# A change to a kernel

A Trainium2 kernel in Tile for eight cores. Each change is traced through the code before it is run; then its result is given, and at the end why.

## The inputs

From the reference program:

~~~python
D_MODEL = 2048
BATCH = 1
SEQ = 512
DEPTH = 1
HEAD_DIM = 128
MIX_WIDTH = D_MODEL
N_RET_HEADS = MIX_WIDTH // HEAD_DIM // 2
N_DIFF_HEADS = MIX_WIDTH // HEAD_DIM // 2
RET_DK = HEAD_DIM
RET_DV = HEAD_DIM
RET_WIDTH = N_RET_HEADS * RET_DV
DIFF_DQK = HEAD_DIM // 2
DIFF_DV = HEAD_DIM
DIFF_WIDTH = N_DIFF_HEADS * DIFF_DV
D_FF = 4 * D_MODEL
RET_CHUNK = 128
Q_BLOCK = 128
ROPE_THETA = 500000.0
RET_THETA = 10000.0
DIFF_ROT_DIM = DIFF_DQK // 4
NORM_EPS = 1e-6
GN_EPS = 1e-5
IN_SPLITS = (RET_WIDTH, RET_WIDTH, RET_WIDTH, RET_WIDTH,
             N_DIFF_HEADS * 2 * DIFF_DQK, N_DIFF_HEADS * 2 * DIFF_DQK, DIFF_WIDTH)
IN_WIDTH = sum(IN_SPLITS)
kernel_name = "hybrid_retention_diffattn_block"
_drawn_inputs = setup_float32
def setup_float32(seed: int = 0) -> dict:
    key = jax.random.key(0)
    ks = jax.random.split(key, 18)
    f32 = jnp.float32
    x = jax.random.normal(ks[0], (BATCH, SEQ, D_MODEL), f32)
    c = jax.random.normal(ks[1], (BATCH, D_MODEL), f32)
    w_ada = jax.random.normal(ks[2], (DEPTH, D_MODEL, 6 * D_MODEL), f32) * (0.5 * D_MODEL ** -0.5)
    b_ada = jax.random.normal(ks[3], (DEPTH, 6 * D_MODEL), f32) * 0.02
    norm1_w = 1.0 + 0.05 * jax.random.normal(ks[4], (DEPTH, D_MODEL), f32)
    norm2_w = 1.0 + 0.05 * jax.random.normal(ks[5], (DEPTH, D_MODEL), f32)
    w_in = jax.random.normal(ks[6], (DEPTH, D_MODEL, IN_WIDTH), f32) * D_MODEL ** -0.5
    ret_gn_w = 1.0 + 0.05 * jax.random.normal(ks[7], (DEPTH, RET_WIDTH), f32)
    diff_lq1 = 0.1 * jax.random.normal(ks[8], (DEPTH, DIFF_DQK), f32)
    diff_lk1 = 0.1 * jax.random.normal(ks[9], (DEPTH, DIFF_DQK), f32)
    diff_lq2 = 0.1 * jax.random.normal(ks[10], (DEPTH, DIFF_DQK), f32)
    diff_lk2 = 0.1 * jax.random.normal(ks[11], (DEPTH, DIFF_DQK), f32)
    diff_subln_w = 1.0 + 0.05 * jax.random.normal(ks[12], (DEPTH, DIFF_WIDTH), f32)
    w_out = jax.random.normal(ks[13], (DEPTH, MIX_WIDTH, D_MODEL), f32) * MIX_WIDTH ** -0.5
    w_mlp1 = jax.random.normal(ks[14], (DEPTH, D_MODEL, D_FF), f32) * D_MODEL ** -0.5
    w_mlp2 = jax.random.normal(ks[15], (DEPTH, D_FF, D_MODEL), f32) * D_FF ** -0.5
    final_norm_w = 1.0 + 0.05 * jax.random.normal(ks[16], (D_MODEL,), f32)
    return {"x": x, "c": c, "w_ada": w_ada, "b_ada": b_ada, "norm1_w": norm1_w,
            "norm2_w": norm2_w, "w_in": w_in, "ret_gn_w": ret_gn_w,
            "diff_lq1": diff_lq1, "diff_lk1": diff_lk1, "diff_lq2": diff_lq2,
            "diff_lk2": diff_lk2, "diff_subln_w": diff_subln_w, "w_out": w_out,
            "w_mlp1": w_mlp1, "w_mlp2": w_mlp2, "final_norm_w": final_norm_w}
def setup_float32(seed=0):
    import zlib
    import numpy as np
    out = dict(_drawn_inputs(seed))
    spreads = {}
    factors = {'norm1_w': 3.733,
     'ret_gn_w': 8.0,
     'diff_lq1': 5.977,
     'diff_lk1': 64.0,
     'diff_lq2': 64.0,
     'diff_subln_w': 32.2,
     'norm2_w': 8.0,
     'diff_lk2': 8.0}
    for name, (base, spread) in spreads.items():
        noise = np.random.default_rng([zlib.crc32(name.encode()), seed]).standard_normal(out[name].shape)
        drawn = base * np.exp(spread * noise) if base else spread * noise
        out[name] = __import__('jax').numpy.asarray(drawn.astype(out[name].dtype))
    for name, factor in factors.items():
        out[name] = (out[name] * factor).astype(out[name].dtype)
    return out
def setup_inputs():
    return {k: jnp.asarray(v).astype(jnp.bfloat16) for k, v in setup_float32(0).items()}
~~~

## The kernel

This version passes the check below. Parts that the changes do not touch are left out, as marked.

~~~python
import math
import ml_dtypes
import numpy as np
import concourse.bass as bass
from concourse import mybir
BF = mybir.dt.bfloat16
F32 = mybir.dt.float32
ALU = mybir.AluOpType
ACTF = mybir.ActivationFunctionType
AX = mybir.AxisListType
CORES = [list(range(8))]
ALL = ("core_a", "core_b", "hbm")
D = 2048
T = 512
KT = 16
def input_shard_spec():
    return {
        "c": (None, ALL),
        "w_ada": (None, ALL, None),
        "ret_gn_w": (None, ALL),
        "diff_subln_w": (None, ALL),
        "w_mlp1": (None, None, ALL),
        "w_mlp2": (None, ALL, None),
    }
def _tables():
    p = np.arange(128)
    ident = np.eye(128, dtype=np.float64)
    perm_r = np.zeros((128, 128))
    for m in range(64):
        perm_r[m + 64, m] = -1.0
        perm_r[m, m + 64] = 1.0
    perm_d = np.zeros((128, 128))
    for c in range(2):
        for m in range(8):
            perm_d[64 * c + m + 8, 64 * c + m] = -1.0
            perm_d[64 * c + m, 64 * c + m + 8] = 1.0
    mask = np.where(p[None, :] > p[:, None], -1e30, 0.0)
    pos = np.arange(T, dtype=np.float64)
    inv_r = 10000.0 ** (-np.arange(0, 128, 2, dtype=np.float64) / 128)
    ang_r = inv_r[p % 64][:, None] * pos[None, :]
    inv_d = 500000.0 ** (-np.arange(0, 16, 2, dtype=np.float64) / 16)
    ang_d = inv_d[p % 8][:, None] * pos[None, :]
    rot = ((p % 64) < 16)[:, None]
    cos_d = np.where(rot, np.cos(ang_d), 1.0)
    sin_d = np.where(rot, np.sin(ang_d), 0.0)
    sel = np.zeros((128, 64))
    for h in range(2):
        for q in range(128):
            sel[q, 32 * h + 16 * h + q % 16] = 1.0
    tab = np.concatenate(
        [perm_d, mask, cos_d, sin_d, sel, perm_r, np.cos(ang_r), np.sin(ang_r)], axis=1
    )
    jsum = (p[:, None] % 16 == p[None, :] % 16).astype(np.float32)
    gam = 1.0 - 2.0 ** (-5.0 - np.arange(8, dtype=np.float64))
    d = np.arange(T)[None, None, :] - p[None, :, None]
    dec = np.where(d >= 0, np.exp(np.maximum(d, 0) * np.log(gam)[:, None, None]), 0.0)
    dec = dec * 128.0 ** -0.5
    b = lambda a: a.astype(ml_dtypes.bfloat16)
    return b(ident), b(tab), jsum, b(dec.reshape(8 * 128, T))
class _Model:
    def __init__(self):
        self.t = {"pe": 8000.0, "dve": 8000.0, "act": 9000.0, "pool": 9000.0, "sp": 9500.0, "dma": 9900.0}
        self.ready, self.touched, self.free, self.rings, self.softs, self.psums = {}, {}, {}, {}, set(), set()
        self.end = self.now = 0.0
        self.cfg = (128, 128)
        self.freed, self.hold = set(), False
    def name(self, x):
        return x if isinstance(x, str) else getattr(x, "tensor", x).name
    def when(self, x):
        if isinstance(x, str) and x[0] == "#":
            return self.avail(x[-1], len(x) - 1)
        return self.ready.get(self.name(x), 1e12 if isinstance(x, str) else 0.0)
    def soft(self, tile):
        self.softs.add(self.name(tile[:]))
    def key(self, name):
        self.ready[name] = self.end
    def pick(self, tag, by=None):
        n = {"X": 4, "Y": 2, "Z": 2, "b1k": 10}[tag]
        ring = self.rings.setdefault(tag, [None] * n)
        ok = [i for i in range(n) if ring[i] is None or ring[i] in self.freed]
        assert ok, tag
        if by is not None:
            return max((i for i in ok if self.touched.get(ring[i], 0.0) <= by), key=lambda i: self.touched.get(ring[i], 0.0))
        return min(ok, key=lambda i: self.touched.get(ring[i], 0.0) if ring[i] else -1.0)
    def slot(self, tag, i, tile):
        nm = self.name(tile[:])
        if tag != "b1k":
            self.psums.add(nm)
        old = self.rings[tag][i]
        if old:
            self.free[nm] = self.touched.get(old, 0.0)
        self.rings[tag][i] = nm
    def done(self, tile):
        self.freed.add(self.name(tile[:]))
    def mark(self, name, tile):
        self.ready[name] = self.ready[self.name(tile[:])]
    def avail(self, tag, k):
        n = {"X": 4, "Y": 2, "Z": 2}[tag]
        ring = self.rings.setdefault(tag, [None] * n)
        t = sorted((self.touched.get(r, 0.0) if r else 0.0) for r in ring if r is None or r in self.freed)
        return t[k - 1] if len(t) >= k else 1e12
    def est(self, need):
        if isinstance(need, list):
            return max([self.t["pe"]] + [self.when(k) for k in need]), "pe"
        if need[0] == "ctl":
            return max([self.now] + [self.when(k) for k in need[1]]), "ctl"
        which, method, a, k = need
        if which == "any":
            sa, sd = self.start("act", a, k), self.start("dve", a, k) + 60
            return (sa, "act") if sa <= sd else (sd, "dve")
        return self.start(which, a, k), which
    def faster_act(self, dst, src):
        return self.est(("any", "copy", (dst, src), {}))[1] == "act"
    def io(self, args, kw):
        aps = [a for a in list(args) + list(kw.values()) if hasattr(a, "tensor")]
        outs = [kw["out"]] if "out" in kw else aps[:1]
        if "accum_out" in kw:
            outs = outs + [kw["accum_out"]]
        insn = [a for k, a in kw.items() if hasattr(a, "tensor") and k not in ("out", "accum_out")]
        pos = [a for a in args if hasattr(a, "tensor")]
        return aps, outs, (pos if "out" in kw else pos[1:]) + insn
    def start(self, which, args, kw):
        _, outs, insn = self.io(args, kw)
        start = self.t[which]
        for a in insn:
            nm = self.name(a)
            if nm not in self.softs:
                start = max(start, self.ready.get(nm, 0.0))
        for a in outs:
            start = max(start, self.free.get(self.name(a), 0.0))
        return start
    def exchange(self, dst, src, gather):
        start = max(self.t["pool"], self.when(src)) + 400
        self.t["pool"] = start
        n = _elems(src) * 2
        n = n * 8 * _bytes(src) / 2 if gather else n
        self.t["dma"] = max(start, self.t["dma"]) + n / 360.0
        self.ready[self.name(dst)] = self.t["dma"] + 320
    def engine(self, eng, which):
        return _Engine(self, eng, which)
    def op(self, which, method, args, kw):
        aps, outs, insn = self.io(args, kw)
        size = lambda a: _free(a)
        if method == "dma_start":
            self.t["sp" if which == "sp" else which] += 60
            self.t["sp"] = max(self.t["sp"], self.t["dma"] - 9000) + 400
            ap = kw["out"]
            n, run = _elems(ap), min(_run(ap), _run(kw["in_"])) * _bytes(ap)
            total = n * _bytes(ap)
            start = max(self.t["dma"], self.t["sp"])
            src = self.ready.get(self.name(kw["in_"]), 0.0)
            if src > start:
                self.ready[self.name(ap)] = self.end = src + 3000
                return
            self.t["dma"] = start + (12 + 0.0424 * run) * total / run / 16
            done = self.t["dma"] + 1500
            self.ready[self.name(ap)] = self.end = done
            return
        start = self.start(which, args, kw)
        slow = any(_bytes(a) == 4 or self.name(a) in self.psums for a in aps if size(a) > 8)
        n = max([size(a) for a in (outs[:1] if method not in ("tensor_reduce", "reduce_max", "bn_stats") else insn[:1])] or [1])
        lat = 150
        if which == "pe":
            n = size(insn[1]) if method == "matmul" else 128
            cost = max(24, n / 1.95)
            cfg = (insn[0].shape[0], insn[0].shape[1]) if method == "matmul" else (128, 128)
            if cfg[1] == 32:
                cost = 0.35 * cost
            if cfg[0] == 64:
                cost = 60 + 0.6 * cost
            if cfg != self.cfg:
                cost, self.cfg = cost + 90, cfg
            if method == "matmul" and _bytes(insn[1]) == 4:
                cost = max(70, 4 * cost)
            lat = 230
        elif which == "act":
            cost = 60 + n / 1.2 + (100 if "accum_out" in kw else 0) + (150 if len(insn) > 2 else 0)
        elif which == "pool":
            cost, lat = 660, 250
        else:
            rate = 1.0 if slow else {"tensor_tensor": 2.0, "tensor_scalar": 3.0, "tensor_copy": 2.0}.get(method, 1.0)
            cost = 68 + n / 0.96 / rate
        self.t[which] = start + cost
        fin = start + cost + lat
        self.end = fin
        for a in outs:
            self.ready[self.name(a)] = fin
        for a in aps:
            self.touched[self.name(a)] = max(self.touched.get(self.name(a), 0.0), fin)
def _free(a):
    n = 1
    for d in a.shape[1:]:
        n *= d
    return n
def _elems(a):
    return _free(a) * a.shape[0]
def _run(a):
    return a.shape[-1]
def _bytes(a):
    return 4 if a.dtype == F32 else 2
class _Engine:
    def __init__(self, model, eng, which):
        self._m, self._e, self._w = model, eng, which
        self.q = None if which == "queue" else _Later(self, which)
    def __getattr__(self, method):
        f = getattr(self._e, method)
        def call(*a, **k):
            self.last = r = f(*a, **k)
            self._m.op(self._w, method, a, k)
            return r
        return call
class _Later:
    def __init__(self, engine, which):
        self._e, self._w = engine, which
    def __getattr__(self, method):
        def call(*a, **k):
            yield (self._w, method, a, k)
            return getattr(self._e, method)(*a, **k)
        return call
def kernel(tc, ins, outs):
    import contextlib
    nc = tc.nc
    ident_np, tab_np, jsum_np, dec_np = _tables()
    const_d = nc.inline_tensor(np.concatenate([ident_np, jsum_np.astype(ident_np.dtype)], axis=1), name="constd")
    tab_d = nc.inline_tensor(tab_np, name="tabd")
    dec_d = nc.inline_tensor(dec_np, name="decd")
    pid = nc.sync.partition_id()
    x, out = ins["x"], outs[0]
    model = _Model()
    V, A, P, S = (model.engine(nc_, n) for nc_, n in ((nc.vector, "dve"), (nc.scalar, "act"), (nc.gpsimd, "pool"), (nc.sync, "sp")))
    PE = model.engine(nc.tensor, "pe")
    E = mybir.EngineType
    with contextlib.ExitStack() as st:
        cp = st.enter_context(tc.sbuf_pool(name="const", bufs=1))
        wp = st.enter_context(tc.sbuf_pool(name="wts", bufs=1))
        sp = st.enter_context(tc.sbuf_pool(name="work", bufs=2))
        pp = st.enter_context(tc.psum_pool(name="ps", bufs=1))
        def bank(name, tag, dt=F32, by=None):
            i = model.pick(tag, by)
            t = pp.tile([128, 512 if dt == F32 else 1024], dt, name=name, tag=f"{tag}{i}", bufs=1)
            model.slot(tag, i, t)
            return t
        done = model.done
        def small(name, n, dt=F32, bufs=2):
            return sp.tile([128, n], dt, name=name, tag=name, bufs=bufs)
        def buf():
            i = model.pick("b1k")
            t = sp.tile([128, 512], BF, name="b1k", tag=f"b1k{i}", bufs=1)
            model.slot("b1k", i, t)
            return t
        ada1_r = cp.tile([128, 8, 32], F32, name="ada1_r")
        ada2_r = cp.tile([128, 8, 16], F32, name="ada2_r")
        ada4_r = cp.tile([128, 8, 32], F32, name="ada4_r")
        ada3_r = cp.tile([128, 8, 16], F32, name="ada3_r")
        rs_r = [cp.tile([128, D], BF, name=f"rs_r{t}") for t in range(4)]
        xr = [cp.tile([128, 8, 512], BF, name=f"xr{g}") for g in range(2)]
        og = [xr[t // 2][:].rearrange("p r f -> p (r f)")[:, t % 2 * 2048 : t % 2 * 2048 + 2048] for t in range(4)]
        shared = [ada1_r, ada2_r, ada4_r, ada3_r, *rs_r, *xr]
        cc = st.enter_context(
            tc.collective(replica_groups=CORES, shared_outs=[t[:] for t in shared], sems=30)
        )
        st.enter_context(
            tc.manual_schedule(engines={E.PE, E.DVE, E.Activation, E.Pool, E.SP})
        )
        sems = list(cc.sems)
        nhalf = cp.tile([128, 4], F32, name="nhalf")
        V.memset(nhalf[:], -0.5)
        def rsqrt(dst, src, mul, eps):
            V.tensor_scalar(dst, src, mul, eps, ALU.mult, ALU.add)
            P.tensor_tensor(dst, dst, nhalf[:, 0 : dst.shape[1]], ALU.pow)
        def rsqrt_q(dst, src, mul, eps):
            yield from V.q.tensor_scalar(dst, src, mul, eps, ALU.mult, ALU.add)
            yield from P.q.tensor_tensor(dst, dst, nhalf[:, 0 : dst.shape[1]], ALU.pow)
        def mean_sq(sq, ps, eps=False):
            yield [sq]
            pj = ps[:, 508:509]
            if eps:
                mm(pj, jsum[:], epsd[:, 0:1], start=True, stop=False)
            mm(pj, jsum[:], sq[:], start=not eps, stop=True)
            return pj
        def copy_q(dst, src):
            yield ("any", "copy", (dst, src), {})
            if model.faster_act(dst, src):
                A.copy(dst, src)
            else:
                V.tensor_copy(dst, src)
        def exchange_q(dst, src, **pat):
            yield ("pool", "exchange", (dst, src), {})
            exchange(dst, src, **pat)
        def exchange(dst, src, **pat):
            s = sems.pop(0)
            inc = cc.remote_dma_broadcast_einops(dst, src, remote_sem=s, **pat)
            cc.wait_inc(s, inc, acquire=[dst])
            model.exchange(dst, src, "repeat" in pat)
        last = {}
        def mm(*a, **k):
            last["pe"] = PE.matmul(*a, **k)
            return last["pe"]
        def after(load, on):
            tc.add_manual_dep(
                load.ins,
                on.ins.name,
                mybir.DependencyInfo(mybir.DependencyClass.Sync, mybir.DependencyReason.DATA),
                reason="pace",
            )
        def drain(filler):
            while True:
                try:
                    next(filler)
                except StopIteration as e:
                    return e.value
        cT = cp.tile([128, 2], BF, name="cT")
        const = cp.tile([128, 256], BF, name="const")
        ident = const[:, 0:128]
        v1 = cp.tile([96, 128], BF, name="v1")
        v2 = cp.tile([34, 128], BF, name="v2")
        xo = cp.tile([128, 4, 256], BF, name="xo")
        def w8(name, *shape):
            return wp.tile([128, *shape], BF, name=name, tag="w8", bufs=9)
        wada = {}
        def load_ada(i, c, eng=S):
            if c == 0:
                wada[i] = w8(f"wada{i}", 2, D)
            model.soft(wada[i])
            d = eng.dma_start(
                out=wada[i][:, :, c * 1024 : (c + 1) * 1024],
                in_=ins["w_ada"][0, :, i * D + c * 1024 : i * D + (c + 1) * 1024].rearrange("(k p) n -> p k n", p=128),
            )
            model.key(f"wada{i}{c}")
            return d
        A.dma_start(out=cT[:], in_=ins["c"][0, :].rearrange("(k p) -> p k", p=128))
        A.dma_start(out=const[:], in_=const_d[:, :])
        load_ada(0, 0, A)
        for t in range(4):
            S.dma_start(
                out=xo[:, t, :],
                in_=x[0, bass.ds(pid * 16 + t * 128, 16), :].rearrange("q (a c) -> a q c", a=8),
            )
        load_ada(0, 1)
        load_ada(1, 0)
        load_ada(1, 1)
        S.dma_start(out=v2[0:16, :], in_=ins["norm1_w"][0, :].rearrange("(k p) -> k p", p=128))
        S.dma_start(out=v1[:], in_=ins["b_ada"][0, :].rearrange("(k p) -> k p", p=128))
        S.dma_start(out=v2[16:32, :], in_=ins["norm2_w"][0, :].rearrange("(k p) -> k p", p=128))
        S.dma_start(out=v2[32:33, :], in_=ins["ret_gn_w"][0:1, :])
        S.dma_start(out=v2[33:34, :], in_=ins["diff_subln_w"][0:1, :])
        cth = cp.tile([128, 2], F32, name="cth")
        A.activation(cth[:], cT[:], ACTF.Tanh, scale=0.5)
        cs2 = cp.tile([128, 2], F32, name="cs2")
        V.scalar_tensor_tensor(cs2[:], cth[:], 1.0, cT[:], ALU.add, ALU.mult)
        cs = cp.tile([128, 2], BF, name="cs")
        V.tensor_scalar(cs[:], cs2[:], 0.5, None, ALU.mult)
        jsum = cp.tile([128, 128], F32, name="jsum")
        V.tensor_scalar(jsum[:], const[:, 128:256], 1.0 / D, None, ALU.mult)
        epsd = cp.tile([128, 4], F32, name="epsd")
        V.memset(epsd[:], 1e-6 * D / 8)
        identf = cp.tile([128, 128], F32, name="identf")
        def kt_view(xs, t):
            return xs[:].rearrange("p (t a c q) -> p t c a q", c=2, t=2, q=16)[:, t]
        xs0 = [buf() for _ in range(2)]
        def xs_evac(t, eng):
            src = px[:, t * 256 : t * 256 + 256].rearrange("p (c a q) -> p c a q", c=2, q=16)
            return eng(kt_view(xs0[t // 2], t % 2), src)
        def xs0_start():
            xs_evac(0, V.tensor_copy)
            last["xs0"] = xs_evac(1, A.copy)
            exchange(xr[0][:], xs0[0][:], repeat="R p f -> S p R f")
        ssq = cp.tile([128, 4], F32, name="ssq")
        pj0 = bank("pj0", "X")
        rs0 = cp.tile([128, 4], F32, name="rs0")
        xn0 = [buf() for _ in range(2)]
        px = bank("px", "Z", BF)
        def own(g):
            ts = (2 * g, 2 * g + 1)
            g2 = slice(2 * g, 2 * g + 2)
            for t in ts:
                junk = small("junk", 256, BF, 4)
                if t % 2 == 0:
                    A.activation(junk[:], xo[:, t, :], ACTF.Square, accum_out=ssq[:, t : t + 1])
                else:
                    V.scalar_tensor_tensor(
                        junk[:], xo[:, t, :], 1.0, xo[:, t, :], ALU.mult, ALU.mult, accum_out=ssq[:, t : t + 1]
                    )
            mm(pj0[:, g2], jsum[:], ssq[:, g2], start=True, stop=True)
            rsqrt(rs0[:, g2], pj0[:, g2], 1.0, 1e-6)
        def own_t(g):
            ts = (2 * g, 2 * g + 1)
            for t in ts:
                V.tensor_scalar(
                    xn0[g][:, t % 2 * 256 : t % 2 * 256 + 256], xo[:, t, :], rs0[:, t : t + 1], None, ALU.mult
                )
            for t in ts:
                for c in range(2):
                    o = t % 2 * 256 + c * 128
                    PE.transpose(px[:, t * 256 + c * 128 : t * 256 + c * 128 + 128], xn0[g][:, o : o + 128], ident)
        own(0)
        own(1)
        own_t(0)
        xs0_start()
        win = {"d": [], "r": []}
        def load_win(kind, k0, n, on=None):
            lo, hi = (4, 7) if kind == "d" else (0, 4)
            if k0 % 8 == 0:
                win[kind].append(w8(f"win{kind}{k0}", 8, hi - lo, 128))
                model.soft(win[kind][-1])
            yield
            for g_ in range(lo, hi):
                d = S.dma_start(
                    out=win[kind][k0 // 8][:, k0 % 8 : k0 % 8 + n, g_ - lo, :],
                    in_=ins["w_in"][0, k0 * 128 : (k0 + n) * 128, bass.ds(pid * 128 + g_ * 1024, 128)].rearrange(
                        "(k p) n -> p k n", p=128
                    ),
                )
                for k in range(k0, k0 + n):
                    model.key(f"w{kind}{'qv'[g_ - lo >= 2]}{k}")
                if on is not None:
                    after(d, on)
                    on = None
                yield
        badat = cp.tile([128, 96], F32, name="badat")
        vec = cp.tile([128, 34], F32, name="vec")
        def ada_mm(chunks, name):
            pa = None
            for ci, i in enumerate(chunks):
                for t in range(16):
                    if t % 8 == 0:
                        yield [f"wada{i}{t // 8}", cs] + ([] if pa else ["#Z"])
                    if pa is None:
                        pa = bank(f"pa{name}", "Z")
                    for k in range(2):
                        mm(
                            pa[:, ci * 16 + t : ci * 16 + t + 1],
                            wada[i][:, k, t * 128 : (t + 1) * 128],
                            cs[:, k : k + 1],
                            start=(k == 0),
                            stop=(k == 1),
                        )
            n = 16 * len(chunks)
            part = cp.tile([128, n], F32, name=f"part{name}")
            last[f"part{name}"] = yield from V.q.tensor_copy(part[:], pa[:, 0:n])
            done(pa)
            last[f"partt{name}"] = part
        def ada_exchange(name, recv):
            yield from exchange_q(recv[:], last[f"partt{name}"][:], repeat="R p f -> S p R f")
        def ada_mod(name, recv, base):
            n = recv.shape[2]
            mod = cp.tile([128, n], F32, name=f"mod{name}")
            yield from V.q.tensor_reduce(mod[:], recv[:].rearrange("p r t -> p t r"), AX.X, ALU.add)
            yield from V.q.tensor_tensor(mod[:], mod[:], badat[:, base : base + n], ALU.add)
            return mod
        drain(ada_mm([0, 1], "1"))
        own_t(1)
        pv1 = bank("pv1", "X", BF)
        PE.transpose(pv1[:, 0:96], v1[:], ident[0:96, 0:96])
        PE.transpose(pv1[:, 128:162], v2[:], ident[0:34, 0:34])
        V.tensor_copy(badat[:], pv1[:, 0:96])
        V.tensor_copy(vec[:], pv1[:, 128:162])
        warm = bank("warm", "X")
        for _ in range(18):
            mm(warm[:, 0:256], const[:, 0:128], const[:, 0:256], start=True, stop=True)
        drain(ada_exchange("1", ada1_r))
        mod1 = drain(ada_mod("1", ada1_r, 0))
        for t_ in (pj0, px, pv1, warm):
            done(t_)
        sh1 = mod1[:, 0:16]
        a1 = cp.tile([128, 16], F32, name="a1")
        V.scalar_tensor_tensor(a1[:], mod1[:, 16:32], 1.0, vec[:, 0:16], ALU.add, ALU.mult)
        def pull(gen, n=100):
            for _ in range(n):
                if next(gen, gen) is gen:
                    break
        qkT = [wp.tile([128, 2, T], BF, name=f"qkT{h}") for h in range(2)]
        vtm = [wp.tile([128, 4, 128], BF, name=f"vtm{h}") for h in range(2)]
        sg = [wp.tile([128, 2, 128], BF, name=f"sg{g}") for g in range(2)]
        pqb, pvb = {}, {}
        hT = [wp.tile([128, KT, 256], BF, name=f"hT{g}", tag="h", bufs=2) for g in range(2)]
        def xkt(g, kt):
            return xr[g][:].rearrange("p R (t k q) -> p R t k q", t=2, q=16)[:, :, :, kt, :]
        def modulate(g, k0, k1):
            for kt in range(k0, k1):
                dst = hT[g][:, kt, :].rearrange("p (t R q) -> p R t q", t=2, q=16)
                src = xkt(g, kt)
                if g == 0 or kt % 3:
                    last["mod"] = V.tensor_scalar(dst, src, a1[:, kt : kt + 1], sh1[:, kt : kt + 1], ALU.mult, ALU.add)
                else:
                    A.activation(dst, src, ACTF.Identity, bias=sh1[:, kt : kt + 1], scale=a1[:, kt : kt + 1])
                model.key(f"h{g}{kt}")
        pull(load_win("d", 0, 4, last["part1"]))
        model.soft(hT[0])
        model.soft(hT[1])
        pull(load_win("d", 4, 4))
        xs_evac(2, A.copy)
        modulate(0, 0, 6)
        after(xs_evac(3, A.copy), last["mod"])
        exchange(xr[1][:], xs0[1][:], repeat="R p f -> S p R f")
        modulate(0, 6, 8)
        for k in range(8, KT, 4):
            pull(load_win("d", k, 4, last["mod"] if k == 8 else None))
        tabd = cp.tile([128, 1344], BF, name="tabd")
        tabr = cp.tile([128, 1152], BF, name="tabr")
        S.dma_start(out=tabd[:], in_=tab_d[:, 0:1344])
        perm_d, mask = tabd[:, 0:128], tabd[:, 128:256]
        perm_r = tabr[:, 0:128]
        sel = [tabd[:, 1280 + 32 * i : 1280 + 32 * (i + 1)] for i in range(2)]
        cos_t = {"d": tabd[:, 256:768], "r": tabr[:, 128:640]}
        sin_t = {"d": tabd[:, 768:1280], "r": tabr[:, 640:1152]}
        lqk = cp.tile([128, 4, 64], BF, name="lqk")
        for i, n in enumerate(("diff_lq1", "diff_lk1", "diff_lq2", "diff_lk2")):
            S.dma_start(out=lqk[:, i, :], in_=ins[n][0:1, :].broadcast_to([128, 64]))
        lr = [load_win("r", k, 8) for k in (0, 8)]
        for l in lr:
            pull(l, 3)
        S.dma_start(out=tabr[:], in_=tab_d[:, 1344:2496])
        dec = cp.tile([128, T], BF, name="dec")
        S.dma_start(out=dec[:], in_=dec_d[bass.ds(pid * 128, 128), :])
        for l in lr:
            pull(l)
        wout = wp.tile([128, 2, D], BF, name="wout")
        for h in range(2):
            S.dma_start(out=wout[:, h, :], in_=ins["w_out"][0, bass.ds(pid * 128 + h * 1024, 128), :])
        fw = cp.tile([128, 256], BF, name="fw")
        S.dma_start(
            out=fw[:],
            in_=ins["final_norm_w"][:].rearrange("(a c) -> a c", a=8).unsqueeze(1).broadcast_to([8, 16, 256]),
        )
        def qk_mm(kind, g, kt):
            if kt == 0:
                pqb[kind, g] = bank("pq", {"d0": "X", "d1": "Y", "r0": "Z", "r1": "Y"}[f"{kind}{g}"])
            for s in range(2):
                mm(
                    pqb[kind, g][:, s * 256 : s * 256 + 256],
                    win[kind][kt // 8][:, kt % 8, s, :],
                    hT[g][:, kt, :],
                    start=(kt == 0 and s == 0),
                    stop=(kt == KT - 1),
                    skip_group_check=True,
                )
        def v_mm(kind, g, kt):
            nv = 128 if kind == "d" else 256
            if kt == 0:
                pvb[kind, g] = bank("pvt", {"d0": "X", "d1": "Y", "r0": "Z", "r1": "Y"}[f"{kind}{g}"])
            for t in range(2):
                mm(
                    pvb[kind, g][:, t * nv : t * nv + nv],
                    hT[g][:, kt, t * 128 : t * 128 + 128],
                    win[kind][kt // 8][:, kt % 8, 2:, :].rearrange("p g n -> p (g n)"),
                    start=(kt == 0 and t == 0),
                    stop=(kt == KT - 1),
                    skip_group_check=True,
                )
        def qkv_d(g):
            for kt in range(KT):
                yield [f"wdq{kt}", f"wdv{kt}", f"h{g}{kt}"] + (["##" + "XY"[g]] if kt == 0 else [])
                qk_mm("d", g, kt)
                v_mm("d", g, kt)
        def qk_r(g):
            for kt in range(KT):
                yield [f"wrq{kt}", f"h{g}{kt}"] + (["#" + "ZY"[g]] if kt == 0 else [])
                qk_mm("r", g, kt)
        def v_r(g):
            for kt in range(KT):
                yield [f"wrv{kt}", f"h{g}{kt}"] + (["#" + "ZY"[g]] if kt == 0 else [])
                v_mm("r", g, kt)
        def evac_qk(kind, g):
            h = "rd".index(kind)
            gs = slice(g * 256, (g + 1) * 256)
            q_ = buf()
            yield from A.q.copy(q_[:], pqb[kind, g][:])
            qa, qb = buf(), buf()
            q, qa3, qb3 = (b_[:].rearrange("p (a n) -> p a n", a=2) for b_ in (q_, qa, qb))
            yield from V.q.tensor_tensor(qa3, q, cos_t[kind][:, gs].unsqueeze(1).broadcast_to([128, 2, 256]), ALU.mult)
            yield from V.q.tensor_tensor(qb3, q, sin_t[kind][:, gs].unsqueeze(1).broadcast_to([128, 2, 256]), ALU.mult)
            done(pqb[kind, g])
            done(q_)
            if kind == "d":
                yield from copy_q(vtm[1][:, 2 * g : 2 * g + 2, :], pvb["d", g][:, 0:256].rearrange("p (t n) -> p t n", t=2))
                done(pvb["d", g])
            yield [qa, qb, "#X"]
            pr = bank("pr", "X")
            mm(pr[:], perm_r if kind == "r" else perm_d, qb[:], start=True, stop=True)
            yield from V.q.tensor_tensor(qkT[h][:, :, gs], pr[:].rearrange("p (a n) -> p a n", a=2), qa3, ALU.add)
            done(pr)
            done(qa)
            done(qb)
        def evac_v(g):
            t2 = slice(2 * g, 2 * g + 2)
            v4 = pvb["r", g][:].rearrange("p (t s n) -> p t s n", t=2, s=2)
            yield from A.q.copy(vtm[0][:, t2, :], v4[:, :, 0, :])
            th = small("th", 256, F32, 1)
            th3 = th[:].rearrange("p (t n) -> p t n", t=2)
            yield from A.q.activation(th3, v4[:, :, 1, :], ACTF.Tanh, scale=0.5)
            yield from V.q.scalar_tensor_tensor(sg[g][:], th3, 1.0, v4[:, :, 1, :], ALU.add, ALU.mult)
            done(pvb["r", g])
            model.mark(f"v{g}", vtm[0])
        lam_l = cp.tile([128, 5], F32, name="lam_l")
        gnw = cp.tile([128, 2], F32, name="gnw")
        def lam_vectors():
            lp = cp.tile([128, 2, 64], F32, name="lp")
            V.tensor_tensor(lp[:, 0, :], lqk[:, 0, :], lqk[:, 1, :], ALU.mult)
            V.tensor_tensor(lp[:, 1, :], lqk[:, 2, :], lqk[:, 3, :], ALU.mult)
            ls = cp.tile([128, 2], F32, name="ls")
            V.tensor_reduce(ls[:], lp[:], AX.X, ALU.add)
            le = cp.tile([128, 2], F32, name="le")
            A.activation(le[:], ls[:], ACTF.Exp)
            nlam = cp.tile([128, 1], F32, name="nlam")
            V.scalar_tensor_tensor(nlam[:], le[:, 1:2], -0.2, le[:, 0:1], ALU.add, ALU.subtract)
            V.scalar_tensor_tensor(lam_l[:, 0:1], nlam[:], -1.0, nlam[:], ALU.mult, ALU.max)
            V.tensor_scalar(lam_l[:, 0:1], lam_l[:, 0:1], 1.0, None, ALU.max)
            V.reciprocal(lam_l[:, 1:2], lam_l[:, 0:1])
            V.tensor_tensor(lam_l[:, 2:3], nlam[:], lam_l[:, 1:2], ALU.mult)
            V.tensor_tensor(lam_l[:, 3:4], lam_l[:, 1:2], lam_l[:, 1:2], ALU.mult)
            V.tensor_scalar(lam_l[:, 3:4], lam_l[:, 3:4], 1e-5, 1e-35, ALU.mult, ALU.max)
            V.tensor_scalar(lam_l[:, 4:5], lam_l[:, 0:1], 1e-19, 1e17, ALU.mult, ALU.min)
            V.tensor_tensor(lam_l[:, 4:5], lam_l[:, 4:5], lam_l[:, 4:5], ALU.mult)
            V.tensor_scalar(gnw[:, 0:1], vec[:, 32:33], 0.5, None, ALU.mult)
            V.tensor_scalar(gnw[:, 1:2], vec[:, 33:34], 0.8, None, ALU.mult)
        yTs = {}
        def get_yT(g, h):
            yTs[g, h] = sp.tile([128, 2, 128], BF, name="yT", tag=f"yT{h}", bufs=2)
            return yTs[g, h]
        def attend(it):
            yield [qkT[1], "##X" if it < 2 else "###X"]
            n = (it + 1) * 128
            pss = [bank("pss", "X") for _ in range(2)]
            for c in range(2):
                cs_ = slice(64 * c, 64 * c + 64)
                mm(
                    pss[c][:, 0:n],
                    qkT[1][cs_, 0, it * 128 : (it + 1) * 128],
                    qkT[1][cs_, 1, 0:n],
                    start=True,
                    stop=False,
                    skip_group_check=True,
                )
            for c in range(2):
                mm(pss[c][:, n - 128 : n], ident, mask, start=False, stop=True, skip_group_check=True)
            sums, mx, rc = small("sums", 2, bufs=6), small("mx", 2, bufs=6), small("rc", 2, bufs=6)
            pe = [buf(), buf()]
            for c in range(2):
                yield from V.q.reduce_max(mx[:, c : c + 1], pss[c][:, 0:n], AX.X)
                yield from V.q.tensor_scalar(mx[:, c : c + 1], mx[:, c : c + 1], -0.125, None, ALU.mult)
            for c in range(2):
                yield from A.q.activation(
                    pe[c][:, 0:n],
                    pss[c][:, 0:n],
                    ACTF.Exp,
                    bias=mx[:, c : c + 1],
                    scale=0.125,
                    accum_out=sums[:, c : c + 1],
                )
                done(pss[c])
            yield from V.q.reciprocal(rc[:], sums[:])
            yield from V.q.tensor_tensor(rc[:], rc[:], lam_l[:, 1:3], ALU.mult)
            yield from V.q.tensor_scalar(pe[1][:, 0:n], pe[1][:, 0:n], rc[:, 1:2], None, ALU.mult)
            aa = buf()
            yield from V.q.scalar_tensor_tensor(aa[:, 0:n], pe[0][:, 0:n], rc[:, 0:1], pe[1][:, 0:n], ALU.mult, ALU.add)
# ... lines 657 to 709 left out
        def scores(g):
            stl = stls[g] = []
            for j in range(2 * g + 2):
# ... lines 713 to 723 left out
                s_ = sp.tile([128, 256], BF, name="st", tag="st", bufs=6)
# ... lines 725 to 772 left out
        def outproj(g):
            for tl in range(2):
                sb = sp.tile([128, D], BF, name="osb", tag="osb", bufs=2)
                for j in range(4):
                    yield [yTs[g, 0], yTs[g, 1], wout, "#X"]
                    model.hold = g == 0
                    po = bank("po", "X")
                    for h in (1, 0):
                        mm(po[:], yTs[g, h][:, tl, :], wout[:, h, j * 512 : (j + 1) * 512], start=(h == 1), stop=(h == 0))
                    spawn(11 + 20 * g, po_evac(g, tl, j, sb, po))
        left = {}
# ... lines 784 to 798 left out
        def bcast_rows(mod, base, name):
            rb = cp.tile([128, 2, 128], BF, name=f"rb{name}")
            for c in range(2):
                yield from V.q.tensor_copy(
                    rb[:, c, :].rearrange("p (a q) -> p a q", q=16),
                    mod[:, base : base + 16].rearrange("p (a c) -> p c a", c=2)[:, c].unsqueeze(2).broadcast_to([128, 8, 16]),
                )
            return rb
        def row(name, rb):
# ... lines 808 to 819 left out
            rows[name] = cp.tile([128, 256], F32, name=f"row{name}")
# ... lines 821 to 823 left out
        def gather_sum(ts):
            ps = bank("gsum", "Z")
            for i, t in enumerate(ts):
                for h in range(2):
                    for j in range(4):
                        mm(
                            ps[32 * j : 32 * j + 32, i * 256 : i * 256 + 256],
                            sel[h],
                            rs_r[t][:, j * 512 + h * 256 : j * 512 + h * 256 + 256],
                            start=(i == 0 and h == 0),
# ... lines 834 to 838 left out
        x1 = cp.tile([128, 4, 256], F32, name="x1")
        nc.gpsimd.tensor_copy(identf[:], ident)
        def mid(t):
            yield [f"rs{t}", "#Z"]
# ... lines 843 to 877 left out
        def load_w1(k):
            if k % 4 == 0:
                w1.append(w8(f"w1_{k}", 4, 1024))
                model.soft(w1[-1])
            d = S.dma_start(
                out=w1[-1][:, k % 4 : k % 4 + 2, :],
                in_=ins["w_mlp1"][0, k * 128 : (k + 2) * 128, :].rearrange("(k p) n -> p k n", p=128),
            )
            model.key(f"w1{k}")
            return d
        def load_w2(k):
            if k % 2 == 0:
                w2.append(w8(f"w2_{k}", 2, D))
                model.soft(w2[-1])
            d = S.dma_start(out=w2[-1][:, k % 2, :], in_=ins["w_mlp2"][0, k * 128 : (k + 1) * 128, :])
            model.key(f"w2{k}")
            return d
        uTs = {}
        def mlp1(g):
            uT = uTs[g] = wp.tile([128, 8, 256], BF, name="uT", tag="h", bufs=2)
            def mlp1_mm(pu, f, kt, tl=None):
                dst, src = pu[:, f % 2 * 256 : f % 2 * 256 + 256], xkt(g, kt)
                if tl is not None:
                    dst, src = dst.rearrange("p (R t q) -> p R t q", t=2, q=16)[:, :, tl, :], src[:, :, tl, :]
                mm(
                    dst,
                    w1[kt // 4][:, kt % 4, f * 128 : (f + 1) * 128],
                    src,
                    start=(f % 2 == 0 and kt == 0 and not tl),
                    stop=(kt == KT - 1),
                    skip_group_check=True,
                )
# ... lines 910 to 934 left out
        def relu2(g, i, pu):
            uT = uTs[g]
            rl = sp.tile([128, 512], F32, name="rl", tag="f2k", bufs=2)
# ... lines 938 to 950 left out
        G2 = cp.tile([128, D], BF, name="G2")
        g2d = nc.dram_tensor("g2d", [16, 128], BF)
# ... lines 953 to 966 left out
        def mlp2(t):
            uT = uTs[t // 2]
            tl = t % 2
            sb = sp.tile([128, D], BF, name="msb", tag="osb", bufs=2)
# ... lines 971 to 988 left out
        def gate2(t, j, o, width, sb, po):
            c0 = j * 512 + o
            yield from V.q.tensor_tensor(sb[:, c0 : c0 + width], po[:, 0:width], G2[:, c0 : c0 + width], ALU.mult)
            last["msb"] = V.last
            done(po)
            c1 = c0 + width
            c0 = {1024: 0, 1792: 1024, 2048: 1792}.get(c1) if t == 3 else {2048: 0}.get(c1)
            if c0 is not None:
                yield from exchange_q(rs_r[t][:, c0:c1], sb[:, c0:c1], rearrange="R (S q) c -> S (R q) c")
            if c1 == D:
                model.mark(f"ms{t}", rs_r[t])
                spawn(16, final(t))
        def store(t, cols=slice(0, D)):
            return S.dma_start(out=out[0, t * 128 : (t + 1) * 128, cols], in_=og[t][:, cols])
# ... lines 1003 to 1027 left out
        def final_last(t):
# ... lines 1029 to 1033 left out
            for j in range(4):
                for h in range(2):
                    mm(
                        ps[32 * j : 32 * j + 32, 0:256],
                        sel[h],
                        rs_r[t][:, j * 512 + h * 256 : j * 512 + h * 256 + 256],
                        start=False,
# ... lines 1041 to 1066 left out
        def spawn(prio, gen):
            step([prio, len(tasks), None, gen])
        def step(t):
            t[2] = next(t[3], None)
            if t[2] is not None:
                tasks.append(t)
        def seq(*gens):
            for g_ in gens:
                yield from g_() if callable(g_) else g_
        def flag(name):
            def go():
                model.ready[name] = model.now
                return
                yield
            return go
        def do(fn, *a):
            def go():
                fn(*a)
                return
                yield
            return go
        def wait(*names):
            yield ("ctl", list(names))
        def step_loads():
            while units and not (model.hold or len(units) < 3 and model.when("xm1") > 1e9) and model.t["dma"] <= model.t["pe"] + 1500:
                d = units.pop(0)()
                after(d, last["pe"])
        def keep_clock(until):
            n = int((until - model.t["pe"] - 200) / (150 if until > 31000 else 230))
            if n > 0 and 24500 < until < 100000 and model.avail("X", 1) <= model.t["pe"]:
                b_ = bank("warm", "X", by=model.t["pe"])
                for _ in range(n):
                    PE.matmul(b_[:, 0:256], const[:, 0:128], const[:, 0:256], start=True, stop=True)
                done(b_)
        def run():
# ... lines 1102 to 1114 left out
        def row_g1():
            mod2 = yield from ada_mod("2", ada2_r, 32)
            rb = yield from bcast_rows(mod2, 0, "g1")
            yield from row("g1", rb)
        def row_a2():
            mod4 = yield from ada_mod("4", ada4_r, 48)
            rows["sh2"] = mod4[:, 0:16]
            a2 = cp.tile([128, 16], F32, name="a2")
            yield from V.q.scalar_tensor_tensor(a2[:], mod4[:, 16:32], 1.0, vec[:, 16:32], ALU.add, ALU.mult)
            rb = yield from bcast_rows(a2, 0, "a2")
            yield from row("a2", rb)
        def g2_chain():
            mod3 = yield from ada_mod("3", ada3_r, 80)
            yield from g2_rows(mod3)
# ... lines 1129 to 1134 left out
        for i in (2, 3, 4):
            load_ada(i, 0)
            load_ada(i, 1)
        load_w1(0)
        units += [lambda k=k: load_w1(k) for k in range(2, KT, 2)]
        late = [lambda c=c: load_ada(5, c) for c in range(2)] + [lambda k=k: load_w2(k) for k in range(8)]
        def attention(g, p):
            spawn(p, attend(2 * g))
            spawn(p + 1, attend(2 * g + 1))
            spawn(p, seq(lambda: diff_attention(g), flag(f"d{g}")))
        def retain(g, p):
            spawn(p, scores(g))
            spawn(p, seq(wait(f"vg{g}"), lambda: evac_v(g)))
            spawn(p, seq(wait(f"st{g}", f"v{g}"), lambda: retention(g), flag(f"r{g}")))
# ... lines 1149 to 1185 left out
~~~

## The check

Each version is built for the chip and then run in the instruction-level simulator with its race detector on. The run must end, and the outputs must be finite and agree with the reference within bounds. A version can fail by a data race, a semaphore race, a deadlock, NaN or inf, wrong values, a read of memory that it has not written, or a refusal by the build. The simulator fills memory that was never written with NaN and refuses most reads of bytes that still belong to an earlier tile. Tile gives a tile its slot at its first write; tiles of one tag take their slots in the order in which the code first writes them, while other ready work may be reordered; a deadlock over slots is found when the kernel is built.

## Change 1, to the kernel above

~~~diff
--- before.py
+++ after.py
@@ -48,7 +48,7 @@
         for q in range(128):
             sel[q, 32 * h + 16 * h + q % 16] = 1.0
     tab = np.concatenate(
-        [perm_d, mask, cos_d, sin_d, sel, perm_r, np.cos(ang_r), np.sin(ang_r)], axis=1
+        [perm_d, mask, sel, cos_d, sin_d, perm_r, np.cos(ang_r), np.sin(ang_r)], axis=1
     )
     jsum = (p[:, None] % 16 == p[None, :] % 16).astype(np.float32)
     gam = 1.0 - 2.0 ** (-5.0 - np.arange(8, dtype=np.float64))
@@ -328,14 +328,14 @@
             )
             model.key(f"wada{i}{c}")
             return d
+        load_ada(0, 0, A)
         A.dma_start(out=cT[:], in_=ins["c"][0, :].rearrange("(k p) -> p k", p=128))
-        A.dma_start(out=const[:], in_=const_d[:, :])
-        load_ada(0, 0, A)
-        for t in range(4):
-            S.dma_start(
+        for t in (0, 2, 1, 3):
+            (S if t < 2 else A).dma_start(
                 out=xo[:, t, :],
                 in_=x[0, bass.ds(pid * 16 + t * 128, 16), :].rearrange("q (a c) -> a q c", a=8),
             )
+        S.dma_start(out=const[:], in_=const_d[:, :])
         load_ada(0, 1)
         load_ada(1, 0)
         load_ada(1, 1)
@@ -498,12 +498,16 @@
             pull(load_win("d", k, 4, last["mod"] if k == 8 else None))
         tabd = cp.tile([128, 1344], BF, name="tabd")
         tabr = cp.tile([128, 1152], BF, name="tabr")
-        S.dma_start(out=tabd[:], in_=tab_d[:, 0:1344])
+        S.dma_start(out=tabd[:, 0:320], in_=tab_d[:, 0:320])
+        nc.gpsimd.memset(tabd[:, 320:832], 1.0)
+        nc.gpsimd.memset(tabd[:, 832:1344], 0.0)
+        for r in (0, 64):
+            S.dma_start(out=tabd[r : r + 16, 320:1344], in_=tab_d[r : r + 16, 320:1344])
         perm_d, mask = tabd[:, 0:128], tabd[:, 128:256]
         perm_r = tabr[:, 0:128]
-        sel = [tabd[:, 1280 + 32 * i : 1280 + 32 * (i + 1)] for i in range(2)]
-        cos_t = {"d": tabd[:, 256:768], "r": tabr[:, 128:640]}
-        sin_t = {"d": tabd[:, 768:1280], "r": tabr[:, 640:1152]}
+        sel = [tabd[:, 256 + 32 * i : 256 + 32 * (i + 1)] for i in range(2)]
+        cos_t = {"d": tabd[:, 320:832], "r": tabr[:, 128:640]}
+        sin_t = {"d": tabd[:, 832:1344], "r": tabr[:, 640:1152]}
         lqk = cp.tile([128, 4, 64], BF, name="lqk")
         for i, n in enumerate(("diff_lq1", "diff_lk1", "diff_lq2", "diff_lk2")):
             S.dma_start(out=lqk[:, i, :], in_=ins[n][0:1, :].broadcast_to([128, 64]))
~~~

### Trace

1. The diff, in order.
 - `_tables`: the column blocks of `tab` are reordered, with `sel` moved ahead of `cos_d` and `sin_d`.
 - Start-up loads: `load_ada(0, 0, A)` moves ahead of the `cT` load. The `const` load moves from A to S. The four `xo` loads run in the order 0, 2, 1, 3, with t = 0, 1 on S and t = 2, 3 on A. Tiles: `wada0` (tag w8), `cT`, `xo`, `const`.
 - `tabd`: one DMA of 1344 columns becomes a DMA of columns 0:320, two gpsimd memsets (320:832 and 832:1344), and two 16-partition DMAs of 320:1344.
 - The views `sel`, `cos_t["d"]` and `sin_t["d"]` get new offsets. No semaphore call, PSUM bank or tag changes.

2. Column sums of the new `tab`. `perm_d` is 0:128, `mask` 128:256, `sel` (64 columns) 256:320, `cos_d` 320:832, `sin_d` 832:1344, `perm_r` 1344:1472, cosine r 1472:1984 and sine r 1984:2496. The first part still ends at 1344, so `tab_d[:, 1344:2496]` still fills the 1152 columns of `tabr`. There `perm_r` is at 0:128, cosine at 128:640 and sine at 640:1152, unchanged.

3. The views. `sel[0]` is 256:288 and `sel[1]` is 288:320, which match columns `32 * h` of the host `sel`. `cos_t["d"]` is 320:832 and `sin_t["d"]` is 832:1344. `perm_d` and `mask` keep their places. All agree with step 2. Printed readers use the names `sel[h]`, `cos_t[kind]`, `sin_t[kind]`, `mask` and `perm_d`, never raw offsets.

4. Do the memsets give what the table held? The host has `rot = ((p % 64) < 16)`, with cosine 1.0 and sine 0.0 elsewhere. The rotated partitions are p = 0..15 and 64..79.
 - The loop `for r in (0, 64)` loads `tabd[r : r + 16, 320:1344]` from the same rows of `tab_d`: exactly 0..15 and 64..79.
 - Partition 16 keeps 1.0 and 0.0, partition 63 too, partition 79 is loaded, and 80..127 keep the constants.
 - 1.0 and 0.0 are exact in bf16, so the final contents equal the old ones.

5. Is every byte of `tabd` written before its first read? Columns 0:320 come from a DMA on 128 partitions. Columns 320:1344 come from the memsets on 128 partitions. Nothing is left at NaN.

6. Do the memsets and the small DMAs race? They overlap on partitions 0..15 and 64..79. The memsets are written first in the code, on Pool, and the DMAs follow on S. Both go through the tile `tabd`, and Tile records write-after-write on tile accesses, so the DMA gets a wait on the memset. `nc.gpsimd` bypasses only the `_Engine` cost model, not that tracking. The multiplies in `evac_qk` read full partitions and therefore depend on both writers. The order holds.

7. Are the memsets legal? SBUF is a memory gpsimd can write, the tile is bf16, the start partition is 0 and the byte offsets 640 and 1664 are aligned. No Pool op reads the result, so the warning about Q7 cores not being ordered against each other does not apply. The DMAs starting at partition 64 are plain copies of 2048-byte runs with matching 16 x 1024 shapes.

8. Can S waiting on Pool close a cycle? On Pool the memsets follow the exchange of `xr[1]`.
 - That exchange needs `xs_evac(3, A.copy)`, which waits on `last["mod"]`. That needs `a1`, `xr[0]` and the first ada exchange.
 - Those need `wada0`, `wada1`, `v1`, `v2`, `xo` and `const`, all issued on S or A ahead of the `tabd` loads.
 - If Pool also stands in the wait for other cores' data, each peer's send stands before its own memsets and needs no later S load.
 - The `winr` loads behind the stalled DMAs are needed only by later work. No cycle forms.

9. Tag w8 has 9 buffers. First-write order is wada0, wada1, wind0, wind8, winr0, winr8, wada2, wada3, wada4, so `w1_0` is the tenth and reuses the slot of `wada0`, long consumed by `ada_mm`. Moving `load_ada(0, 0, A)` leaves this order as it was.

10. Start-up readers. `cT` is read by the Tanh and by `cs2`. `const` is read by `jsum`, the transposes and `warm`. `xo[:, t, :]` is read in `own`. Every load stands above its first reader in the code. The Trainium skill's DMA page says completion is not FIFO per issuing engine, so queue order would not protect these reads. Tile's semaphores on each tile do. The four `xo` loads still cover t = 0..3, each with 8·16 = 128 partitions by 256 columns.

11. Is `pid` usable on A? `pid = nc.sync.partition_id()` is made through the sync engine, and the loads t = 2 and t = 3 now use `bass.ds(pid * 16 + t * 128, 16)` from A. Every printed use of `pid` in the old code is on S. If `pid` were a bare SP register, A could not read it. If it is an expression lowered on the engine that uses it, the load is sound. The printed lines do not settle this, and the Trainium skill does not say. HWDGE from ACT is itself legal, and the slice stays in range: 7·16 + 384 + 16 = 512.

12. The cost model. The DMA estimates change, so `run` may interleave tasks otherwise. The ready time of `tabd` is now that of its last small load. `run` is left out. The printed generators still ask for `#X`, `#Y` or `#Z` before taking a bank, and real ordering comes from tile tracking rather than from estimates. `pj0` and `px` are picked before any changed wait.

13. Weighing. Offsets, table values, coverage and waits all close. The riskiest new memory access is the pair of small DMAs over the memset area, closed by their common tile `tabd`. The remaining doubt is `pid` on the Activation queue, which would show as a build refusal, and no printed line demonstrates it. The forecast is a pass.

Verdict before the run: it passes the check (chance of passing: 77 in 100).

### Result

The version was refused by the build.

~~~text
AssertionError: Invalid engine Activation for AP AP(tensor=DRamTensorHandle(name='x', shape=VecI64([1, 512, 2048]), dtype=dt.bfloat16, base_partition=0, manual_sbuf_range=None, manual_base_name=None, donated_from=None), offset=RuntimeValue(val=BinaryOp(left=RuntimeValue(val=BinaryOp(left=RuntimeValue(val=BinaryOp(left=RuntimeValue(val=RegisterHandle(name="SP_tmp_partition_id_94", engine=SP), min_val=0, max_val=7, guaranteed_mod_val=0, out_of_modulus=1), right=RuntimeValue(val=16, min_val=16, max_val=16, guaranteed_mod_val=0, out_of_modulus=16), op=mult), min_val=0, max_val=112, guaranteed_mod_val=0, out_of_modulus=16), right=RuntimeValue(val=256, min_val=256, max_val=256, guaranteed_mod_val=0, out_of_modulus=256), op=add), min_val=256, max_val=368, guaranteed_mod_val=0, out_of_modulus=16), right=RuntimeValue(val=2048, min_val=2048, max_val=2048, guaranteed_mod_val=0, out_of_modulus=2048)
~~~

## Trying a fix

Step 11 left this open. `SP_tmp_partition_id_94` with engine=SP is `pid`; times 16 plus 256 is t = 2, the first load that `(S if t < 2 else A)` gives to Activation. t = 3 has the same slip. Both must be issued on S, which owns the register.

~~~diff
--- before.py
+++ after.py
@@ -332,5 +332,5 @@
         A.dma_start(out=cT[:], in_=ins["c"][0, :].rearrange("(k p) -> p k", p=128))
         for t in (0, 2, 1, 3):
-            (S if t < 2 else A).dma_start(
+            S.dma_start(
                 out=xo[:, t, :],
                 in_=x[0, bass.ds(pid * 16 + t * 128, 16), :].rearrange("q (a c) -> a q c", a=8),
~~~

All four `xo` loads now use the SP register on S, in the changed order 0, 2, 1, 3, as every other printed use of `pid` does. No tile, tag or semaphore is added. The refusal could have hidden a fault in the `tabd` memsets and small loads, or in the left-out `run` under shifted estimates. Steps 4 to 8 hold on recounting, so a pass is likely. Chance of passing: 86 in 100.

The patched version passed the check.

The run confirms that with t = 2 and t = 3 back on S the build accepts the addresses, and that the changed `tabd` table and memsets pass with the rest; the patched version was not run on a chip. The patch cures the fault for the check. It gives up issuing two `xo` loads from A, a part of the change; the order 0, 2, 1, 3 stays. The other place to mend is where `pid` is made, so that A has a value of its own.

## Why change 1 failed

The rule comes from the build's message: a runtime address held in a register can be used only by a DMA issued from the engine that owns the register. `pid = nc.sync.partition_id()` puts the core number on SP. Before the change every printed use of `pid` (`xo`, `w_in`, `dec_d`, `w_out`) was issued through S, and that protected these loads.

On a chip. The build refuses this version, so no program exists and nothing reaches a chip.

The trace in hindsight. Step 11 reached the place and named the mechanism, then left it open: "The printed lines do not settle this". Step 13 named its form, a build refusal, but set it aside because "no printed line demonstrates it" and forecast a pass.

The printed lines gave more than that. `pid = nc.sync.partition_id()` is a call on one engine's handle, engines run separate instruction streams, and nothing printed makes such a value for `nc.scalar`. The alternative, an expression "lowered on the engine that uses it", was kept open without a printed line for it, and the message rules it out.

Step 10 checked the same four loads for coverage and readers, but not the engine of their address. The table offsets of steps 2 and 3, the rotated partitions of step 4 and the w8 order of step 9 recount correctly, and the patched version, which keeps them, passed.

To carry over. When a change moves a DMA with a runtime address to another issuing engine, find the engine on which each value in that address was created. A `partition_id()` taken from `nc.sync` does not serve a load issued from `nc.scalar`.
